# A change to a kernel

A Trainium2 kernel in Tile. Each change is traced through the code before it is run; then its result is given, and at the end why.

## The inputs

From the reference program:

~~~python
D_MODEL = 1024
BATCH = 1
SEQ = 256
DEPTH = 2
N_META = 16
EPS = 1e-6
GATE_CLAMP = 1.0 - 1e-6
CONV_DIM = D_MODEL // 2
CONV_K = 31
MLA_HEADS = D_MODEL // 128
Q_RANK = D_MODEL // 4
KV_RANK = D_MODEL // 8
NOPE_DIM = 64
ROPE_DIM = 32
V_DIM = 64
QK_DIM = NOPE_DIM + ROPE_DIM
ROPE_BASE = 10000.0
Q_BLOCK = 128
HGRN_HEADS = D_MODEL // 256
HGRN_DK = 128
HGRN_DV = (D_MODEL // 2) // HGRN_HEADS
HGRN_CHUNK = 64
D_FF = 4 * D_MODEL
N_BRANCH = 3
SPLIT_SIZES = (
    2 * CONV_DIM,
    Q_RANK,
    KV_RANK,
    ROPE_DIM,
    HGRN_HEADS * HGRN_DK,
    HGRN_HEADS * HGRN_DK,
    HGRN_HEADS * HGRN_DV,
    HGRN_HEADS * HGRN_DV,
    N_BRANCH * D_MODEL,
)
SPLIT_POINTS = tuple(int(s) for s in np.cumsum(SPLIT_SIZES)[:-1])
N_IN = int(sum(SPLIT_SIZES))
kernel_name = 'hybrid_conv_mla_hgrn2_block'
_drawn_inputs = setup_inputs
def setup_inputs(seed: int = 0) -> dict:
    key = jax.random.key(seed)
    ks = iter(jax.random.split(key, 32))
    def nrm(shape, scale):
        return jax.random.normal(next(ks), shape, jnp.float32) * scale
    def gain(shape):
        return 1.0 + 0.1 * nrm(shape, 1.0)
    D = D_MODEL
    return {
        'x': nrm((BATCH, SEQ, D), 1.0),
        'meta': nrm((N_META, D), 1.0),
        'norm1_g': gain((DEPTH, D)),
        'w_in': nrm((DEPTH, D, N_IN), D ** -0.5),
        'conv_w': nrm((DEPTH, CONV_K, CONV_DIM), CONV_K ** -0.5),
        'conv_b': nrm((DEPTH, CONV_DIM), 0.02),
        'conv_ln_g': gain((DEPTH, CONV_DIM)),
        'conv_ln_b': nrm((DEPTH, CONV_DIM), 0.02),
        'w_conv_out': nrm((DEPTH, CONV_DIM, D), CONV_DIM ** -0.5),
        'q_a_norm_g': gain((DEPTH, Q_RANK)),
        'w_uq': nrm((DEPTH, Q_RANK, MLA_HEADS * QK_DIM), Q_RANK ** -0.5),
        'kv_a_norm_g': gain((DEPTH, KV_RANK)),
        'w_ukv': nrm((DEPTH, KV_RANK, MLA_HEADS * (NOPE_DIM + V_DIM)), KV_RANK ** -0.5),
        'q_norm_g': gain((DEPTH, QK_DIM)),
        'k_norm_g': gain((DEPTH, QK_DIM)),
        'w_attn_out': nrm((DEPTH, MLA_HEADS * V_DIM, D), (MLA_HEADS * V_DIM) ** -0.5),
        'hgrn_lb_logits': nrm((DEPTH, HGRN_HEADS * HGRN_DK), 1.0),
        'hgrn_norm_g': gain((DEPTH, HGRN_HEADS * HGRN_DV)),
        'w_hgrn_out': nrm((DEPTH, HGRN_HEADS * HGRN_DV, D), (HGRN_HEADS * HGRN_DV) ** -0.5),
        'w_out': nrm((DEPTH, D, D), D ** -0.5),
        'norm2_g': gain((DEPTH, D)),
        'w_ff1': nrm((DEPTH, D, D_FF), D ** -0.5),
        'w_ff2': nrm((DEPTH, D_FF, D), D_FF ** -0.5),
    }
def setup_inputs(seed=0):
    import zlib
    import numpy as np
    out = dict(_drawn_inputs(seed))
    spreads = {}
    factors = {'conv_b': 3.347,
     'conv_ln_b': 6.706,
     'q_a_norm_g': 4.802,
     'kv_a_norm_g': 2.855,
     'q_norm_g': 4.829,
     'k_norm_g': 5.112}
    for name, (base, spread) in spreads.items():
        noise = np.random.default_rng([zlib.crc32(name.encode()), seed]).standard_normal(out[name].shape)
        drawn = base * np.exp(spread * noise) if base else spread * noise
        out[name] = jnp.asarray(drawn.astype(out[name].dtype))
    for name, factor in factors.items():
        out[name] = (out[name] * factor).astype(out[name].dtype)
    return out
~~~

## The kernel

This version passes the check below. Parts that the changes do not touch are left out, as marked.

~~~python
from contextlib import ExitStack, contextmanager
import numpy as np
import concourse.bass as bass
import concourse.tile as tile
from concourse import mybir
from concourse._compat import with_exitstack
from concourse.masks import make_identity
F32 = mybir.dt.float32
F32R = mybir.dt.float32r
BF16 = mybir.dt.bfloat16
U8 = mybir.dt.uint8
AF = mybir.ActivationFunctionType
ALU = mybir.AluOpType
AX = mybir.AxisListType
P = 128
D = 1024
SEQ = 256
NM = 16
L = SEQ + NM
DEPTH = 2
EPS = 1e-6
CLAMP = 1.0 - 1e-6
KD = D // P
CT = 4
CK = 31
NH = 8
NOPE = 64
ROPE = 32
QK = NOPE + ROPE
VD = 64
HH = 4
FF = 4 * D
KF = FF // P
AHEAD = 500
LAG, INTO = 3, 4
NGATE = 15
NLAT = 8
BRANCHES = (1, 2, 0)
ORDER = "cffiiggccc"
WIN = (0, NM, NM + P)
WROWS = (NM, P, P)
N_HEAD_TILES = 28
C_CONV, C_CQ, C_CKV, C_KR = 0, 1024, 1280, 1408
C_HQ, C_HF, C_HI, C_HG, C_GATE = 1440, 1952, 2464, 2976, 3488
def win_tiles():
    t = [("kr", 0, C_KR, ROPE), ("kv", 0, C_CKV, P)]
    t += [("cq", j, C_CQ + P * j, P) for j in range(2)]
    t += [("q", h, C_HQ + P * h, P) for h in range(HH)]
    groups = {"c": [[("gt", c, C_CONV + 512 + P * c, P), ("a", c, C_CONV + P * c, P)] for c in range(CT)]}
    for kind, c0 in (("f", C_HF), ("i", C_HI), ("g", C_HG)):
        groups[kind] = [[(kind, h, c0 + P * h, P) for h in (h0, h0 + 1)] for h0 in (0, 2)]
    for kind in ORDER:
        t += groups[kind].pop(0)
    for b in BRANCHES:
        t += [("gate", (b, m), C_GATE + D * b + P * m, P) for m in range(KD)]
    return t
PP = {}
_n = 0
for _name, _w in (("clg", CT), ("clb", CT), ("hng", HH), ("cw", CT * CK), ("n1g", KD), ("n2g", KD), ("cb", CT), ("qag", 2),
                  ("kvag", 1), ("lbz", HH), ("qcs", 1), ("kg", 1), ("krg", ROPE)):
    PP[_name] = (_n, _w)
    _n += _w
NPP = _n
NHALF = PP["n1g"][0]
CC = {}
_n = 0
for _name, _w in (("cs", L), ("tc", 3 * ROPE), ("ts", 3 * ROPE), ("causal", P),
                  ("mb", 2 * P), ("m8", P), ("m16", P), ("m32", P)):
    CC[_name] = (_n, _w)
    _n += _w
NCC = _n
@with_exitstack
def block_kernel(ctx, tc, xT_d, pp_d, cc_d, win_d, wuq_d, wukv_d, wbr_d, wout_d, wff1_d, wff2_d, out_d):
    nc = tc.nc
    pe, act, dve, pool = nc.tensor, nc.scalar, nc.vector, nc.gpsimd
    MUL, ADD, SUB = ALU.mult, ALU.add, ALU.subtract
    const = ctx.enter_context(tc.tile_pool(name="const", bufs=1))
    resid = ctx.enter_context(tc.tile_pool(name="resid", bufs=1))
    wsp = ctx.enter_context(tc.tile_pool(name="wsp", bufs=3))
    actp = ctx.enter_context(tc.tile_pool(name="actp", bufs=2))
    small = ctx.enter_context(tc.tile_pool(name="small", bufs=4))
    ps_acc = ctx.enter_context(tc.tile_pool(name="ps_acc", bufs=2, space=bass.MemoryType.PSUM))
    ps_mx = ctx.enter_context(tc.tile_pool(name="ps_mx", bufs=2, space=bass.MemoryType.PSUM))
    ps_hx = ctx.enter_context(tc.tile_pool(name="ps_hx", bufs=2, space=bass.MemoryType.PSUM))
    ps_pt = ctx.enter_context(tc.tile_pool(name="ps_pt", bufs=1, space=bass.MemoryType.PSUM))
    ps_sm = ctx.enter_context(tc.tile_pool(name="ps_sm", bufs=1, space=bass.MemoryType.PSUM))
    def fetch(src, n=1024):
        raw = wsp.tile([P, 1024], F32, name="wraw", tag="wraw")
        nc.sync.dma_start(out=raw[:, :n], in_=src[:, :n])
        return raw
    xT = resid.tile([P, KD, L], F32, name="xT")
    pp = const.tile([P, DEPTH, NPP], F32, name="pp")
    with tc.high_priority(offset=2 * AHEAD):
        nc.scalar.dma_start(out=pp, in_=pp_d)
        for j in range(4):
# ... lines 96 to 98 left out
    pph = const.tile([P, DEPTH, NHALF], F32, name="pph")
    dve.tensor_scalar(out=pph, in0=pp[:, :, :NHALF], scalar1=0.5, scalar2=None, op0=MUL)
    ident = const.tile([P, P], F32, name="ident")
    make_identity(nc, ident)
    ident4 = const.tile([P, ROPE], F32, name="ident4")
    for b in range(4):
        pool.tensor_copy(out=ident4[ROPE * b:ROPE * (b + 1), :], in_=ident[ROPE * b:ROPE * (b + 1), ROPE * b:ROPE * (b + 1)])
    ones = const.tile([P, P], F32, name="ones")
    pool.memset(ones, 1.0)
    pickl = const.tile([P, 2], F32, name="pickl")
# ... lines 109 to 112 left out
    selc = const.tile([P, 32], F32, name="selc")
    pool.memset(selc, 0.0)
    pool.memset(selc[:, 0:1], 1.0 / 512.0)
    mhalf = const.tile([P, 24], F32, name="mhalf")
    pool.memset(mhalf, -0.5)
    omean = const.tile([P, 1], F32, name="omean")
    pool.memset(omean, 1.0 / D)
    sel96 = const.tile([P, 2, 32], F32, name="sel96")
# ... lines 121 to 123 left out
    d0 = const.tile([P, L], F32, name="d0")
# ... lines 125 to 127 left out
    hpad = const.tile([P, CT, CK - 1 + L], F32, name="hpad")
    pool.memset(hpad[:, :, 0:CK - 1], 0.0)
    cs = const.tile([P, L], F32, name="cs")
    rope = const.tile([P, 2, 3, ROPE], F32, name="rope")
    own = const.tile([P, NH], F32, name="own")
    dve.reduce_sum(out=own, in_=ident.rearrange("p (h k) -> p h k", h=NH), axis=AX.X)
    spread8 = const.tile([NM, P], F32, name="spread8")
    pool.tensor_copy(out=spread8.rearrange("p (h k) -> p h k", h=NH), in_=ident[:NM, :NM].unsqueeze(1).broadcast_to([NM, NH, NM]))
    identb = const.tile([P, P], BF16, name="identb")
    causal = const.tile([P, P], BF16, name="causal")
    causal2 = const.tile([P, 2 * (NM + P)], BF16, name="causal2")
    pool.memset(causal2, 0.0)
    zeros = const.tile([P, P], BF16, name="zeros")
    pool.memset(zeros, 0.0)
    masks = const.tile([P, 5 * P], U8, name="masks")
    def load_constants(unit):
        nc.scalar.dma_start(out=cs, in_=cc_d[:, CC["cs"][0]:CC["cs"][0] + L])
        nc.scalar.dma_start(out=rope, in_=cc_d[:, CC["tc"][0]:CC["tc"][0] + 6 * ROPE])
        o = CC["causal"][0]
        stage = unit("stage").rearrange("p h t -> p (h t)")
        nc.scalar.dma_start(out=stage[:, :6 * P], in_=cc_d[:, o:o + 6 * P])
        pool.tensor_copy(out=causal, in_=stage[:, :P])
        for j in range(2):
            o = j * (NM + P) + NM
            pool.tensor_copy(out=causal2[:, o:o + P], in_=stage[:, :P])
        pool.tensor_copy(out=masks, in_=stage[:, P:6 * P])
        pool.tensor_copy(out=identb, in_=ident)
    mask_b = masks[:, 0:2 * P].rearrange("p (h t) -> p h t", h=2)
    mask_l = {8 << j: masks[:, (2 + j) * P:(3 + j) * P] for j in range(3)}
    def par(l, name, j=0, n=1):
        o = PP[name][0] + j
        return pp[:, l, o:o + n]
    def hpar(l, name, j=0, n=1):
        o = PP[name][0] + j
        return pph[:, l, o:o + n]
    def psum_acc():
        return ps_acc.tile([P, 512], F32, name="acc", tag="acc")
    def psum_mx():
        return ps_mx.tile([P, 512], F32, name="mx", tag="mx")
    def psum_hx():
        return ps_hx.tile([P, 512], F32, name="hx", tag="hx")
    def psum_pt():
        return ps_pt.tile([P, 512], F32, name="pt", tag="pt")
    def psum_sm():
        return ps_sm.tile([P, 512], F32, name="sm", tag="sm")
    newest, dense_mms, begun = {}, [], []
    def piece(src, raw=None):
        with tc.high_priority(offset=AHEAD):
            raw = raw or fetch(src)
            hi = wsp.tile([P, 1024], F32R, name="whi", tag="whi", bufs=4)
            cast = act.copy(out=hi, in_=raw)
            begun.append(len(dense_mms))
            if len(begun) > LAG:
                tc.add_manual_dep(cast.ins, dense_mms[begun[-1 - LAG] + INTO].name,
                                  mybir.DependencyInfo(mybir.DependencyClass.NoSync, mybir.DependencyReason.DATA), reason="lead")
            lo = wsp.tile([P, 1024], F32R, name="wlo", tag="wlo", bufs=4)
            newest["lo"] = dve.tensor_tensor(out=lo, in0=raw, in1=hi.bitcast(F32), op=SUB).ins
        return hi, lo
    def split(hi, lo, src):
        act.copy(out=hi, in_=src)
        dve.tensor_tensor(out=lo, in0=src, in1=hi.bitcast(F32), op=SUB)
    def mm3(out, whi, wlo, xhi, xlo, start, stop):
        dense_mms.append(pe.matmul(out, whi, xhi, start=start, stop=False).ins)
        pe.matmul(out, wlo, xhi, start=False, stop=False)
        pe.matmul(out, whi, xlo, start=False, stop=stop)
    @contextmanager
    def together():
        traced = nc.cur_bb.bb.instructions
        last = traced[-1]
        yield
        start = next(k for k in reversed(range(len(traced))) if traced[k] is last) + 1
        mms = [i for i in traced[start:] if i.engine == last_pe]
        for a, b in zip(mms, mms[1:]):
            tc.add_manual_dep(b, a.name, mybir.DependencyInfo(mybir.DependencyClass.NoSync, mybir.DependencyReason.DATA),
                              reason="together")
    last_pe = mybir.EngineType.PE
    def rsqrt(out, src, n):
        pool.tensor_tensor(out=out, in0=src, in1=mhalf[:out.shape[0], :n], op=ALU.pow)
    def spread_rows(r, dst, wins, t0):
        n = len(wins)
        dg = small.tile([P, 3, P], F32, name="dg", tag="dg", bufs=1)
        dve.tensor_tensor(
            out=dg[:, :n, :], in0=ident.unsqueeze(1).broadcast_to([P, n, P]),
            in1=r.unsqueeze(2).broadcast_to([P, n, P]), op=MUL)
        with together():
            for j, (w, a, b) in enumerate(wins):
                pe.matmul(dst[:, a - t0:b - t0], ones, dg[:, j, a - w:b - w], start=True, stop=True)
    WALL = ((0, 0, 128), (NM, 128, 144), (NM + P, 144, 272))
    def rms_spread(sq, wcol, wins, t0, rtile=None):
# ... lines 217 to 221 left out
        me = small.tile([P, 4], F32, name="me", tag="me")
        dve.tensor_scalar(out=me[:, :n], in0=sm[:, :n], scalar1=EPS, scalar2=None, op0=ADD)
        r = rtile if rtile is not None else small.tile([P, 4], F32, name="r", tag="r")
# ... lines 225 to 228 left out
    ssum = resid.tile([P, L], F32, name="ssum")
    wkr = resid.tile([P, KD, ROPE], F32, name="wkr")
    def add_square(dst, x, k):
        if k == 0:
            act.activation(out=dst, in_=x, func=AF.Square)
        else:
            n = x.shape[1]
            q = small.tile([P, L], F32, name="sqx", tag="sqx", bufs=1)
            act.activation(out=q[:, :n], in_=x, func=AF.Square)
            dve.tensor_tensor(out=dst, in0=dst, in1=q[:, :n], op=ADD)
    def scaled_input(l):
        return (actp.tile([P, KD, L], F32R, name="xghi", tag="ahi"), actp.tile([P, KD, L], F32R, name="xglo", tag="alo"))
    def scale_input(xg, l, k):
        ins = act.activation(out=xg[0][:, k, :], in_=xT[:, k, :], func=AF.Copy, scale=par(l, "n1g", k))
        dve.scalar_tensor_tensor(out=xg[1][:, k, :], in0=xT[:, k, :], scalar=par(l, "n1g", k),
                                 in1=xg[0][:, k, :].bitcast(F32), op0=MUL, op1=SUB)
        return ins
    lb = const.tile([P, 8, HH], F32, name="lb")
# ... lines 247 to 258 left out
    for l in range(DEPTH):
        last = l == DEPTH - 1
        T0 = NM if last else 0
        N = L - T0
# ... lines 263 to 269 left out
        hhi = actp.tile([P, KD, L], F32R, name="hhi", tag="ahi")
        hlo = actp.tile([P, KD, L], F32R, name="hlo", tag="alo")
        r1 = small.tile([P, 4], F32, name="r1", tag="r1", bufs=1)
        rb = rms_spread(ssum, omean, WALL, 0, rtile=r1)
        def normed(k):
            h32 = row("h32", "mr", 2)
            dve.scalar_tensor_tensor(out=h32, in0=xT[:, k, :], scalar=par(l, "n1g", k), in1=rb[:, :L], op0=MUL, op1=MUL)
            split(hhi[:, k, :], hlo[:, k, :], h32)
        mixer = tc.tile_pool(name=f"mixer{l}", bufs=1)
        mp = mixer.__enter__()
        t4p = tc.tile_pool(name=f"t4_{l}", bufs=7)
        t4 = t4p.__enter__()
        gpool = tc.tile_pool(name=f"gates{l}", bufs=NGATE)
        gp = gpool.__enter__()
        m2pool = tc.tile_pool(name=f"m2_{l}", bufs=1)
        m2p = m2pool.__enter__()
        rowpool = tc.tile_pool(name=f"row_{l}", bufs=1)
        rowp = rowpool.__enter__()
        def unit(name, dt=F32):
            return t4.tile([P, HH, L], dt, name=name, tag="u")
        hwpool = tc.tile_pool(name=f"hw_{l}", bufs=3)
        hwp = hwpool.__enter__()
        def pair(name):
            return hwp.tile([P, 2, L], F32, name=name, tag="hw")
        def half(name, tag, bufs):
            return m2p.tile([P, 512], F32, name=name, tag=tag, bufs=bufs)
        def row(name, tag, bufs):
            return rowp.tile([P, L], F32, name=name, tag=tag, bufs=bufs)
# ... lines 298 to 303 left out
        by_head = lambda t: t.rearrange("p (h t) -> p h t", h=HH)
        tiles = win_tiles()
        def win_acc(j, n0):
            hi, lo = piece(win_d[l, j], first["kv"] if l == 0 and j == 1 else None)
            xh, xl = xg if j < NLAT else (hhi, hlo)
            ps = psum_hx() if j < NLAT and j % 2 == 0 else psum_acc()
            for k in range(KD):
                o = k * P
                mm3(ps[:, :L - n0], hi[:, o:o + P], lo[:, o:o + P], xh[:, k, n0:], xl[:, k, n0:],
                    k == 0, k == KD - 1)
            return ps
# ... lines 315 to 322 left out
        def rope_keys(j):
            with tc.high_priority(offset=AHEAD):
                raw = first["kr"] if l == 0 else fetch(win_d[l, j], KD * ROPE)
                by_term = raw[:, :KD * ROPE].rearrange("p (k j) -> p k j", k=KD)
                dve.tensor_tensor(out=wkr, in0=by_term, in1=par(l, "n1g", 0, KD).unsqueeze(2).broadcast_to([P, KD, ROPE]), op=MUL)
            ps = psum_hx()
            for k in range(KD):
                b = k % 4 * ROPE
                pe.matmul(ps[b:b + ROPE, :L], wkr[:, k, :], xT[:, k, :], start=(k < 4), stop=(k >= 4))
            act.copy(out=krT, in_=ps[:, :L])
        def head_tile(j):
            kind, i, _, _ = tiles[j]
            if kind == "kr":
                rope_keys(j)
                return
            n0 = T0 if kind in ("q", "g") else 0
            ps = win_acc(j, n0)[:, :L - n0]
            with tc.high_priority(offset=200):
                take(kind, i, ps, n0)
# ... lines 342 to 373 left out
        scr = [actp.tile([P, 2, HH, L], F32, name=f"scr{t}", tag=t) for t in ("ahi", "alo")]
# ... lines 375 to 377 left out
        def latent_steps():
# ... lines 379 to 391 left out
            ra = mp.tile([P, 4, 6], F32, name="ra")
# ... lines 393 to 400 left out
            kr = mp.tile([P, 4, 3, ROPE], F32, name="kr")
            krr = mp.tile([P, 3, 2, ROPE], F32, name="krr")
            dve.tensor_tensor(out=kr[:, 0], in0=sm[:, 32:32 + 3 * ROPE].rearrange("p (w j) -> p w j", w=3),
                              in1=r1[:, 0:3].unsqueeze(2).broadcast_to([P, 3, ROPE]), op=MUL)
            krs = mp.tile([P, 2, 3], F32, name="krs")
# ... lines 406 to 440 left out
            rq = mp.tile([P, 2, 3, NH], F32, name="rq")
# ... lines 442 to 453 left out
            kvm = m2p.tile([P, 2, NH, NM], F32R, name="kvm", tag="k", bufs=3)
# ... lines 455 to 458 left out
            rcs = small.tile([P, 1], F32, name="rcs", tag="rcs")
            dve.tensor_copy(out=rcs, in_=rcm[:, 0:1])
            mla.update(qT=qT, kT=kT, vv=vv, rq=rq)
            for w in range(3):
# ... lines 463 to 481 left out
                ks = small.tile([P, 4, NH], F32, name="ks", tag="ks")
# ... lines 483 to 501 left out
        def attention_steps():
# ... lines 503 to 508 left out
            def finish(w, po):
                r = rows(w)
                split(ybhi[:, :, WIN[w]:WIN[w] + r], yblo[:, :, WIN[w]:WIN[w] + r], po[:, :, :r])
            maxs = {w: small.tile([P, 4, NH], F32, name="mxs", tag="mxs") for w in qtiles}
            metas = {w: small.tile([P, NH, NM], F32, name="pm", tag="pm", bufs=2) for w in (1, 2)}
# ... lines 514 to 546 left out
            def scores(w, hs):
                nk, n = WIN[w] + P, len(hs)
                s = psum_mx()
                out = [s[:, j * nk:(j + 1) * nk] for j in range(n)]
                if n == 2:
                    pe.matmul(s[:, :2 * nk], identb, causal2, start=True, stop=False)
                for j, (h, sh) in enumerate(zip(hs, out)):
                    pe.matmul(sh, qT[h // 4][:, h % 4, WIN[w]:WIN[w] + P], kT[h // 4][:, h % 4, :nk],
                              start=(n == 1), stop=(j == 1))
                if n == 1:
                    pe.matmul(out[0][:, nk - P:], identb, causal, start=False, stop=True)
                return out
# ... lines 559 to 589 left out
            def turned(w, c, pt, a, b):
                if (w, c) not in pts_of:
                    pts_of[w, c] = half("pts", "at", 2)
                act.copy(out=pts_of[w, c][:, a:b], in_=pt[:, a:b])
            def values(w, c):
                pts = pts_of[w, c]
                if c is None:
                    return meta_values(w, pts)
                if c == 0:
                    po_of[w] = by_pair(psum_sm())
                    pe.matmul(po_of[w], zeros, causal.unsqueeze(1).broadcast_to([P, NH // 2, P]), start=True, stop=False)
                by_key = pts[:, :2 * w * P].rearrange("p (h w t) -> p h w t", h=2, w=w)
                for kw in range(w):
# ... lines 603 to 608 left out
            def meta_values(w, ptm):
                for c in range(NH // 2):
                    pe.matmul(po_of[w][:, c, :], vv[0][:, c * P:(c + 1) * P], ptm[:, :P], start=False, stop=(c == NH // 2 - 1))
                state["whole"] = w
# ... lines 613 to 615 left out
            for i in range(-2, nu + 2):
                yield
                now = scored = None
                with together():
                    if 0 <= i < nu:
                        now = turn(*units[i], ready.pop(i))
                    elif i == nu:
                        pt = psum_pt()
                        pe.transpose(pt[:, :P], metas[2].rearrange("p h k -> p (h k)"), ident)
                        now = (2, None, pt, 0, P)
                    for wc in due:
                        values(*wc)
                    due = []
                    if i + 2 < nu:
                        scored = scores(*units[i + 2])
                if now is not None:
                    turned(*now)
                    if now[1] is None or i >= nu or units[i][1][-1] % 2 == 1:
                        due = [now[:2]]
                if scored is not None:
                    ready[i + 2] = weights(*units[i + 2], scored)
                if "whole" in state:
                    w = state.pop("whole")
                    finish(w, po_of[w])
        def hgrn_steps():
            yield after("f", HH - 1)
            if l == 1:
                for h in range(HH):
                    dve.tensor_scalar(out=kk[:, h, :], in0=kk[:, h, :], scalar1=lb[:, 7, h:h + 1], scalar2=None, op0=MUL)
            for hp in range(2):
                lf = pair("lf")
                lff = lf.rearrange("p h t -> p (h t)")
                dve.tensor_scalar(out=lf, in0=kk[:, 2 * hp:2 * hp + 2, :], scalar1=CLAMP, scalar2=None, op0=ALU.min)
                with tc.issue_after(sig["f"].ins):
                    sig["ln"] = act.activation(out=lff, in_=lff, func=AF.Ln, scale=-1.0, bias=1.0)
                for h in range(2):
                    dve.tensor_tensor_scan(out=bb[:, 2 * hp + h, :], data0=d0, data1=lf[:, h, :], initial=0.0, op0=MUL, op1=ADD)
            yield
            at = {w: by_head(half(f"at{w}", "h", 6)) for w in (1, 2)}
            for w in (1, 2):
                pool.memset(at[w], 0.0)
            own32 = lambda h: slice(ROPE * h, ROPE * h + NM)
            at[0] = mp.tile([P, NM], F32, name="at0")
            atm = mp.tile([P, SEQ], F32, name="atm")
            vmeta = half("vmeta", "h", 6)
            for t in (at[0], atm, vmeta):
                pool.memset(t, 0.0)
            atx = by_head(half("atx", "h", 6))
            flat2 = lambda t: t.rearrange("p h t -> p (h t)")
            et = small.tile([P, 6, HH], F32, name="et", tag="et", bufs=1)
            for hp in range(2):
                hs2 = slice(2 * hp, 2 * hp + 2)
                kk2, qq2, bb2 = kk[:, hs2, :], qq[:, hs2, :], bb[:, hs2, :]
                blk = lambda t, n: flat2(t).rearrange("p (b n) -> p b n", n=n)
                dd, ep, en = pair("dd"), pair("ep"), pair("en")
                b8 = blk(bb2, 8)
                dve.tensor_tensor(out=blk(dd, 8), in0=b8, in1=b8[:, :, 3:4].broadcast_to([P, 68, 8]), op=SUB)
                act.activation(out=flat2(ep), in_=flat2(dd), func=AF.Exp)
                act.activation(out=flat2(en), in_=flat2(dd), func=AF.Exp, scale=-1.0)
                dve.tensor_tensor(out=flat2(ep), in0=flat2(qq2), in1=flat2(ep), op=MUL)
                dve.tensor_tensor(out=flat2(en), in0=flat2(kk2), in1=flat2(en), op=MUL)
                ps = psum_hx().rearrange("p (w h t) -> p w h t", w=2, h=2)
                for w in (1, 2):
                    for h in range(2):
                        pe.matmul(ps[:, w - 1, h, :], en[:, h, WIN[w]:WIN[w] + P], ep[:, h, WIN[w]:WIN[w] + P],
                                  start=True, stop=True)
                for w in (1, 2):
                    dve.copy_predicated(out=at[w][:, hs2, :], mask=mask_b, data=ps[:, w - 1, :, :])
                if not last:
                    ps0 = psum_hx()
                    for h in range(2):
                        o = own32(2 * hp + h)
                        pe.matmul(ps0[o, :NM], en[:, h, :NM], ep[:, h, :NM], start=True, stop=True)
                    for h in range(2):
                        o = own32(2 * hp + h)
                        dve.copy_predicated(out=at[0][o, :], mask=mask_b[o, 0, o], data=ps0[o, :NM])
                yield
                for hs in (8, 16, 32):
                    o = 0 if hs == 8 else NM
                    nb = (L - o) // (2 * hs)
                    vb = lambda t: t[:, :, o:].rearrange("p h (b n) -> p h b n", n=2 * hs)
                    dl, ql, kl = pair("dl"), pair("ql"), pair("kl")
                    pool.memset(kl, 0.0)
                    dve.tensor_tensor(out=vb(dl), in0=vb(bb2), in1=vb(bb2)[:, :, :, hs - 1:hs].broadcast_to([P, 2, nb, 2 * hs]), op=SUB)
                    act.activation(out=vb(dl)[:, :, :, hs:], in_=vb(dl)[:, :, :, hs:], func=AF.Exp)
                    act.activation(out=vb(dl)[:, :, :, :hs], in_=vb(dl)[:, :, :, :hs], func=AF.Exp, scale=-1.0)
                    qlc = ql[:, :, :nb * hs].rearrange("p h (b n) -> p h b n", n=hs)
                    dve.tensor_tensor(out=qlc, in0=vb(qq2)[:, :, :, hs:], in1=vb(dl)[:, :, :, hs:], op=MUL)
                    dve.tensor_tensor(out=vb(kl)[:, :, :, :hs], in0=vb(kk2)[:, :, :, :hs], in1=vb(dl)[:, :, :, :hs], op=MUL)
                    ps = psum_hx()[:, :256].rearrange("p (w h t) -> p w h t", w=2, h=2)
                    for w in (1, 2):
                        q0 = (WIN[w] - o) // 2
                        for h in range(2):
                            pe.matmul(ps[:, w - 1, h, :], kl[:, h, WIN[w]:WIN[w] + P], ql[:, h, q0:q0 + 64],
                                      start=True, stop=True)
                    for w in (1, 2):
                        dve.copy_predicated(
                            out=flat2(at[w][:, hs2, :]).rearrange("p (b n) -> p b n", n=2 * hs)[:, :, hs:],
                            mask=mask_l[hs].rearrange("p (b n) -> p b n", n=hs),
                            data=flat2(ps[:, w - 1, :, :]).rearrange("p (b n) -> p b n", n=hs))
                    if hs == 8 and not last:
                        ps0 = psum_hx()
                        for h in range(2):
                            pe.matmul(ps0[own32(2 * hp + h), :8], kl[:, h, 0:NM], ql[:, h, 0:8], start=True, stop=True)
                        for h in range(2):
                            o = own32(2 * hp + h)
                            dve.copy_predicated(out=at[0][o, 8:16], mask=mask_l[8][o, o.start // 2:o.start // 2 + 8],
                                                data=ps0[o, 0:8])
                    yield
                q1, k1 = pair("q1"), pair("k1")
                act.activation(out=flat2(q1), in_=flat2(bb2), func=AF.Exp)
                ends = (15, 79, 143, 207, 271)
                for j in (1, 2, 3):
                    dve.tensor_copy(out=et[:, j, hs2], in_=q1[:, :, ends[j]])
                dve.tensor_tensor(out=et[:, 4, hs2], in0=et[:, 1, hs2], in1=et[:, 2, hs2], op=MUL)
                dve.tensor_tensor(out=et[:, 5, hs2], in0=et[:, 4, hs2], in1=et[:, 3, hs2], op=MUL)
                vb = lambda t: t[:, :, NM:].rearrange("p h (b n) -> p h b n", n=64)
                dve.tensor_tensor(out=vb(k1), in0=vb(bb2)[:, :, :, 63:64].broadcast_to([P, 2, 4, 64]), in1=vb(bb2), op=SUB)
                dve.tensor_tensor(out=k1[:, :, :NM], in0=bb2[:, :, NM - 1:NM].broadcast_to([P, 2, NM]), in1=bb2[:, :, :NM], op=SUB)
                act.activation(out=flat2(k1), in_=flat2(k1), func=AF.Exp)
                dve.tensor_tensor(out=flat2(q1), in0=flat2(q1), in1=flat2(qq2), op=MUL)
                dve.tensor_tensor(out=flat2(k1), in0=flat2(k1), in1=flat2(kk2), op=MUL)
                ps = psum_hx()[:, :256].rearrange("p (w h t) -> p w h t", w=2, h=2)
                for w in (1, 2):
                    for h in range(2):
                        pe.matmul(ps[:64, w - 1, h, :], k1[:, h, WIN[w]:WIN[w] + 64], q1[:, h, WIN[w] + 64:WIN[w] + P],
                                  start=True, stop=True)
                for w in (1, 2):
                    act.copy(out=at[w][:64, hs2, 64:], in_=ps[:64, w - 1, :, :])
                yield
                qm = pair("qm")
                bc = lambda j: et[:, j, hs2].unsqueeze(2).broadcast_to([P, 2, 64])
                pool.tensor_copy(out=qm[:, :, 16:80], in_=q1[:, :, 16:80])
                dve.tensor_tensor(out=qm[:, :, 80:144], in0=q1[:, :, 80:144], in1=bc(1), op=MUL)
                dve.tensor_tensor(out=qm[:, :, 144:208], in0=q1[:, :, 144:208], in1=bc(4), op=MUL)
                dve.tensor_tensor(out=qm[:, :, 208:272], in0=q1[:, :, 208:272], in1=bc(5), op=MUL)
                ps = psum_hx()
                with together():
                    for h in range(2):
                        pe.matmul(ps[own32(2 * hp + h), :SEQ], k1[:, h, :NM], qm[:, h, NM:], start=True, stop=True)
                for h in range(2):
                    o = own32(2 * hp + h)
                    act.copy(out=atm[o, :], in_=ps[o, :SEQ])
                dve.tensor_tensor(out=k1[:, :, 16:80], in0=k1[:, :, 16:80], in1=bc(2), op=MUL)
                dve.tensor_tensor(out=q1[:, :, 208:272], in0=q1[:, :, 208:272], in1=bc(3), op=MUL)
                ps = psum_hx()[:, :256].rearrange("p (h t) -> p h t", h=2)
                for h in range(2):
                    pe.matmul(ps[:, h, :], k1[:, h, 16:144], q1[:, h, 144:272], start=True, stop=True)
                act.copy(out=atx[:, hs2, :], in_=ps)
                yield
            yield after("i", HH - 1)
            vtok = {w: half(f"vtok{w}", "h", 6) for w in (1, 2)}
            pss = [psum_hx(), psum_hx(), psum_mx()]
            with together():
                for w in (1, 2):
                    for h in range(HH):
                        pe.transpose(pss[w - 1][:, h * P:(h + 1) * P], vt[:, h, WIN[w]:WIN[w] + P], ident)
                for h in range(HH):
                    pe.matmul(pss[2][own32(h), :P], vt[:, h, :NM], ident, start=True, stop=True)
            for w in (1, 2):
                act.activation(out=vtok[w], in_=pss[w - 1], func=AF.Copy, scale=0.5)
            for h in range(HH):
                act.activation(out=vmeta[own32(h), h * P:(h + 1) * P], in_=pss[2][own32(h), :P], func=AF.Copy, scale=0.5)
            yield
            rp = small.tile([P, 4], F32, name="rp", tag="rp", bufs=1)
# ... lines 781 to 784 left out
            for w in qtiles:
                r = rows(w)
                ps = psum_hx()
                with together():
                    if w == 0:
                        pe.matmul(ps[:r], at[0], vmeta, start=True, stop=True)
                    else:
                        pe.matmul(ps, atm[:, WIN[w] - NM:WIN[w] - NM + P], vmeta, start=True, stop=False)
                        for h in range(HH):
                            hc = slice(h * P, (h + 1) * P)
                            pe.matmul(ps[:, hc], at[w][:, h, :], vtok[w][:, hc], start=False, stop=(w == 1 and h == HH - 1))
                        for h in range(HH if w == 2 else 0):
                            hc = slice(h * P, (h + 1) * P)
                            pe.matmul(ps[:, hc], atx[:, h, :], vtok[1][:, hc], start=False, stop=(h == HH - 1))
                yield after("g", HH - 1)
                on = half("on", "k", 3)
                ss = small.tile([P, 3, HH], F32, name="ss", tag="ss")
                act.activation(out=on[:r], in_=ps[:r], func=AF.Square)
                dve.reduce_sum(out=ss[:r, 0, :], in_=on[:r].rearrange("p (h t) -> p h t", h=HH), axis=AX.X)
                dve.tensor_scalar(out=ss[:r, 1, :], in0=ss[:r, 0, :], scalar1=rp[:r, w:w + 1], scalar2=EPS, op0=MUL, op1=ADD)
                pool.tensor_tensor(out=ss[:r, 2, :], in0=ss[:r, 1, :], in1=mhalf[:r, :HH], op=ALU.pow)
                dve.tensor_scalar(out=ss[:r, 2, :], in0=ss[:r, 2, :], scalar1=r1[:r, w:w + 1], scalar2=None, op0=MUL)
                dve.tensor_tensor(out=on[:r].rearrange("p (h t) -> p h t", h=HH),
                                  in0=ps[:r].rearrange("p (h t) -> p h t", h=HH),
                                  in1=ss[:r, 2, :].unsqueeze(2).broadcast_to([r, HH, P]), op=MUL)
                pt = psum_hx().rearrange("p (h t) -> p h t", h=HH)
                for h in range(HH):
                    pe.transpose(pt[:, h, :r], on[:r, h * P:(h + 1) * P], ident[:r, :r])
                yt = by_head(half("yt", "k", 3))
                dve.tensor_tensor(out=yt[:, :, :r], in0=pt[:, :, :r], in1=sgt[:, :, WIN[w]:WIN[w] + r], op=MUL)
                split(ychi[:, :, WIN[w]:WIN[w] + r], yclo[:, :, WIN[w]:WIN[w] + r], yt[:, :, :r])
                yield
        def conv_steps():
            acc = mp.tile([P, CT, L], F32, name="cacc")
            for c in range(CT):
# ... lines 820 to 824 left out
                for k in range(1, CK):
                    with tc.issue_after(newest["lo"]):
                        dve.scalar_tensor_tensor(out=a, in0=hpad[:, c, T0 + k:T0 + k + N], scalar=hpar(l, "cw", c * CK + k), in1=a,
                                                 op0=MUL, op1=ADD)
                    yield
            def channel_mean(src):
                part = psum_mx()
                with together():
                    for c in (3, 2, 1, 0):
                        pe.matmul(part[32 * c:32 * c + 32, :N], selc, src[:, c, :N], start=True, stop=True)
                t = row("cmean", "mr", 2)
                act.copy(out=t[:, :N], in_=part[:, :N])
                return t
# ... lines 838 to 862 left out
        def gate_tile(i):
            ps = win_acc(N_HEAD_TILES + i, T0)
            gates[i] = gp.tile([P, L], F32, name="gate", tag="gate")
            act.activation(out=gates[i][:, :N], in_=ps[:, :N], func=AF.Tanh, scale=0.5)
        def merge_tile(i):
# ... lines 868 to 883 left out
            if b == 2:
                if m == 0:
                    mix["hi"] = actp.tile([P, KD, L], F32R, name="mhi", tag="ahi")
                    mix["lo"] = actp.tile([P, KD, L], F32R, name="mlo", tag="alo")
# ... lines 888 to 896 left out
        after = lambda kind, i: head_index[kind, i]
# ... lines 898 to 918 left out
        ffn = tc.tile_pool(name=f"ffn{l}", bufs=1)
        fp = ffn.__enter__()
        xhi = actp.tile([P, KD, L], F32R, name="xhi", tag="ahi")
        xlo = actp.tile([P, KD, L], F32R, name="xlo", tag="alo")
# ... lines 923 to 938 left out
        r2 = fp.tile([P, L], F32, name="r2")
        dve.tensor_scalar(out=r2[:, :N], in0=rb2[:, :N], scalar1=1.0 / D, scalar2=EPS, op0=MUL, op1=ADD)
        dve.reciprocal(out=r2[:, :N], in_=r2[:, :N])
        fhi = fp.tile([P, KF, L], F32R, name="fhi")
        flo = fp.tile([P, KF, L], F32R, name="flo")
        for c in range(KF // 2):
            for s in range(2):
                m = 2 * c + s
                ahi, alo = piece(wff1_d[l, m])
                ps = psum_acc() if m % 2 == 0 else psum_hx()
                for k in range(KD):
                    o = k * P
                    mm3(ps[:, :N], ahi[:, o:o + P], alo[:, o:o + P], xhi[:, k, T0:], xlo[:, k, T0:], k == 0, k == KD - 1)
                rl = fp.tile([P, L], F32, name="rl", tag="rl", bufs=3)
# ... lines 953 to 956 left out
        for m in range(KD):
            ps = psum_acc() if m % 2 == 0 else psum_hx()
            for k in range(KF):
                if k % 8 == 0:
# ... lines 961 to 963 left out
            t = fp.tile([P, L], F32, name="t", tag="rl", bufs=3)
            dve.tensor_tensor(out=t[:, :N], in0=ps[:, :N], in1=r2[:, :N], op=MUL)
            dve.tensor_tensor(out=xT[:, m, T0:], in0=xT[:, m, T0:], in1=t[:, :N], op=ADD)
            if last:
                nc.scalar.dma_start(out=out_d[:, m, :], in_=xT[:, m, NM:])
            else:
                if m == 0:
                    xg = scaled_input(l + 1)
                scale_input(xg, l + 1, m)
                add_square(ssum, xT[:, m, :], m)
        ffn.__exit__(None, None, None)
def _constants():
    f32 = np.float32
    half = ROPE // 2
    pos = np.arange(L, dtype=f32)
    inv = (f32(10000.0) ** (-np.arange(half, dtype=f32) / f32(half))).astype(f32)
    ang = (pos[:, None] * inv[None, :]).astype(f32)
    cos, sin = np.cos(ang).astype(f32), np.sin(ang).astype(f32)
    c = np.zeros((P, NCC), f32)
    cs = np.ones((P, L), f32)
    cs[64:80] = cos.T
    cs[80:96] = cos.T
    cs[96:112] = -sin.T
    cs[112:128] = sin.T
    c[:, CC["cs"][0]:CC["cs"][0] + L] = cs
    for w in range(3):
        rows = slice(WIN[w], WIN[w] + P)
        o = CC["tc"][0] + w * ROPE
        c[:, o:o + half], c[:, o + half:o + ROPE] = cos[rows], cos[rows]
        o = CC["ts"][0] + w * ROPE
        c[:, o:o + half], c[:, o + half:o + ROPE] = -sin[rows], sin[rows]
    s, t = np.arange(P)[:, None], np.arange(P)[None, :]
    c[:, CC["causal"][0]:CC["causal"][0] + P] = np.where(t <= s, 0.0, -1e30)
    base = ((s // 8 == t // 8) & (s <= t)).astype(f32)
    c[:, CC["mb"][0]:CC["mb"][0] + 2 * P] = np.tile(base, (1, 2))
    for hs in (8, 16, 32):
        m = ((s // (2 * hs) == t // (2 * hs)) & (s % (2 * hs) < hs)).astype(f32)
        m = m[:, (np.arange(P) % (2 * hs)) >= hs]
        o = CC[f"m{hs}"][0]
        c[:, o:o + P] = np.tile(m, (1, 2))
    return c
def _pack(w, kt, cols):
    lead = w.shape[:-2]
    n = len(lead)
    c = w.shape[-1] // cols
    a = w.reshape(lead + (kt, P, c, cols))
    a = a.transpose(tuple(range(n)) + (n + 2, n + 1, n, n + 3))
    return np.ascontiguousarray(a.reshape(lead + (c, P, kt * cols)))
def _layout(i):
    a = {k: np.asarray(v) for k, v in i.items()}
    x = np.concatenate([a["meta"], a["x"][0]], axis=0)
    xT = x.T.reshape(KD, P, L).transpose(1, 0, 2)
    pp = np.ones((P, DEPTH, NPP), np.float32)
    def put(name, v):
        o, n = PP[name]
        pp[:, :, o:o + n] = v
    cols = lambda v: v.reshape(DEPTH, -1, P).transpose(2, 0, 1)
    put("n1g", cols(a["norm1_g"]))
    put("n2g", cols(a["norm2_g"]))
# ... lines 1023 to 1029 left out
    qg = a["q_norm_g"]
    put("qcs", np.concatenate([qg, qg[:, 80:96], qg[:, 64:80]], axis=1).T[:, :, None])
    pp[:NOPE, :, PP["kg"][0]] = a["k_norm_g"][:, :NOPE].T
    put("cw", a["conv_w"].transpose(0, 2, 1).reshape(DEPTH, CT, P, CK).transpose(2, 0, 1, 3).reshape(P, DEPTH, CT * CK))
    put("krg", np.broadcast_to(a["k_norm_g"][None, :, NOPE:], (P, DEPTH, ROPE)))
    w_in = a["w_in"]
    parts = []
    for _, _, c, n in win_tiles():
        t = _pack(w_in[:, :, c:c + n], KD, n)
        parts.append(np.pad(t, ((0, 0), (0, 0), (0, 0), (0, KD * (P - n)))))
    win = np.concatenate(parts, axis=1)
    uq = a["w_uq"].reshape(DEPTH, 256, NH, QK)
    uq = np.concatenate([uq, uq[..., 80:96], uq[..., 64:80]], axis=3).reshape(DEPTH, 256, NH * P)
    wuq = _pack(uq, 2, 512)
    ukv = a["w_ukv"].reshape(DEPTH, P, NH, NOPE + VD)
    wukv = np.ascontiguousarray(np.concatenate([ukv[..., :NOPE].reshape(DEPTH, P, 512), ukv[..., NOPE:].reshape(DEPTH, P, 512)], axis=2))
    names = ("w_conv_out", "w_attn_out", "w_hgrn_out")
    br = np.concatenate([_pack(a[names[b]], 4, P) for b in BRANCHES], axis=1)
    wbr = br.reshape(DEPTH, 3 * KD // 2, 2, P, 4 * P).transpose(0, 1, 3, 2, 4).reshape(DEPTH, 3 * KD // 2, P, 1024)
    wout = _pack(a["w_out"], KD, P)
    wff1 = _pack(a["w_ff1"], KD, P)
    wff2 = _pack(a["w_ff2"], KF, P).reshape(DEPTH, KD, P, 4, 1024).transpose(0, 1, 3, 2, 4)
    out = [xT, pp, _constants(), win, wuq, wukv, wbr, wout, wff1, wff2]
    return [np.ascontiguousarray(o) for o in out]
def kernel(**inputs):
    import concourse.bacc as _bacc
# ... lines 1056 to 1059 left out
    for n, v in zip(names, _layout(inputs)):
        arrays[f"in_{n}_dram"] = v
        args.append(nc.dram_tensor(f"in_{n}_dram", v.shape, mybir.dt.from_np(v.dtype), kind="ExternalInput").ap())
    args.append(nc.dram_tensor("out_0_dram", (P, KD, SEQ), F32, kind="ExternalOutput").ap())
# ... lines 1064 to 1069 left out
~~~

## The check

Each version is built for the chip and then run in the instruction-level simulator with its race detector on. The run must end, and the outputs must be finite and agree with the reference within bounds. A version can fail by a data race, a semaphore race, a deadlock, NaN or inf, wrong values, a read of memory that it has not written, or a refusal by the build. The simulator fills memory that was never written with NaN and refuses most reads of bytes that still belong to an earlier tile. Tile gives a tile its slot at its first write; tiles of one tag take their slots in the order in which the code first writes them, while other ready work may be reordered; a deadlock over slots is found when the kernel is built.

## Change 1, to the kernel above

~~~diff
--- before.py
+++ after.py
@@ -65,7 +65,7 @@
 CC = {}
 _n = 0
 for _name, _w in (("cs", L), ("tc", 3 * ROPE), ("ts", 3 * ROPE), ("causal", P),
-                  ("mb", 2 * P), ("m8", P), ("m16", P), ("m32", P)):
+                  ("mb", P), ("m8", P // 2), ("m16", P // 2)):
     CC[_name] = (_n, _w)
     _n += _w
 NCC = _n
@@ -139,21 +139,22 @@
     pool.memset(causal2, 0.0)
     zeros = const.tile([P, P], BF16, name="zeros")
     pool.memset(zeros, 0.0)
-    masks = const.tile([P, 5 * P], U8, name="masks")
+    masks = const.tile([P, 2 * P], U8, name="masks")
     def load_constants(unit):
         nc.scalar.dma_start(out=cs, in_=cc_d[:, CC["cs"][0]:CC["cs"][0] + L])
         nc.scalar.dma_start(out=rope, in_=cc_d[:, CC["tc"][0]:CC["tc"][0] + 6 * ROPE])
         o = CC["causal"][0]
         stage = unit("stage").rearrange("p h t -> p (h t)")
-        nc.scalar.dma_start(out=stage[:, :6 * P], in_=cc_d[:, o:o + 6 * P])
+        nc.scalar.dma_start(out=stage[:, :3 * P], in_=cc_d[:, o:o + 3 * P])
         pool.tensor_copy(out=causal, in_=stage[:, :P])
         for j in range(2):
             o = j * (NM + P) + NM
             pool.tensor_copy(out=causal2[:, o:o + P], in_=stage[:, :P])
-        pool.tensor_copy(out=masks, in_=stage[:, P:6 * P])
+        pool.tensor_copy(out=masks, in_=stage[:, P:3 * P])
         pool.tensor_copy(out=identb, in_=ident)
-    mask_b = masks[:, 0:2 * P].rearrange("p (h t) -> p h t", h=2)
-    mask_l = {8 << j: masks[:, (2 + j) * P:(3 + j) * P] for j in range(3)}
+    by_block = lambda t, n: t.rearrange("p (w h t) -> p w h t", w=2, h=2, t=n)
+    mask_b = by_block(masks[:, 0:P], 32)
+    mask_l = {8 << j: by_block(masks[:, P + 64 * j:P + 64 * (j + 1)], 16) for j in range(2)}
     def par(l, name, j=0, n=1):
         o = PP[name][0] + j
         return pp[:, l, o:o + n]
@@ -651,16 +652,18 @@
                 for h in range(2):
                     dve.tensor_tensor_scan(out=bb[:, 2 * hp + h, :], data0=d0, data1=lf[:, h, :], initial=0.0, op0=MUL, op1=ADD)
             yield
-            at = {w: by_head(half(f"at{w}", "h", 6)) for w in (1, 2)}
-            for w in (1, 2):
-                pool.memset(at[w], 0.0)
+            both = m2p.tile([P, 2, HH, P], F32, name="at12", tag="at12")
+            pool.memset(both, 0.0)
+            near = m2p.tile([P, 2, 2, 2, 32], F32, name="near", tag="near")
+            pool.memset(near, 0.0)
+            at = {w: both[:, w - 1] for w in (1, 2)}
             own32 = lambda h: slice(ROPE * h, ROPE * h + NM)
             at[0] = mp.tile([P, NM], F32, name="at0")
             atm = mp.tile([P, SEQ], F32, name="atm")
-            vmeta = half("vmeta", "h", 6)
+            vmeta = half("vmeta", "h", 4)
             for t in (at[0], atm, vmeta):
                 pool.memset(t, 0.0)
-            atx = by_head(half("atx", "h", 6))
+            atx = by_head(half("atx", "h", 4))
             flat2 = lambda t: t.rearrange("p h t -> p (h t)")
             et = small.tile([P, 6, HH], F32, name="et", tag="et", bufs=1)
             for hp in range(2):
@@ -674,13 +677,14 @@
                 act.activation(out=flat2(en), in_=flat2(dd), func=AF.Exp, scale=-1.0)
                 dve.tensor_tensor(out=flat2(ep), in0=flat2(qq2), in1=flat2(ep), op=MUL)
                 dve.tensor_tensor(out=flat2(en), in0=flat2(kk2), in1=flat2(en), op=MUL)
-                ps = psum_hx().rearrange("p (w h t) -> p w h t", w=2, h=2)
-                for w in (1, 2):
-                    for h in range(2):
-                        pe.matmul(ps[:, w - 1, h, :], en[:, h, WIN[w]:WIN[w] + P], ep[:, h, WIN[w]:WIN[w] + P],
-                                  start=True, stop=True)
-                for w in (1, 2):
-                    dve.copy_predicated(out=at[w][:, hs2, :], mask=mask_b, data=ps[:, w - 1, :, :])
+                ps = by_block(psum_hx()[:, :P], 32)
+                with together():
+                    for w in (1, 2):
+                        for h in range(2):
+                            for g in range(4):
+                                t = slice(WIN[w] + 32 * g, WIN[w] + 32 * g + 32)
+                                pe.matmul(ps[32 * g:32 * g + 32, w - 1, h, :], en[:, h, t], ep[:, h, t], start=True, stop=True)
+                dve.copy_predicated(out=near[:, hp], mask=mask_b, data=ps)
                 if not last:
                     ps0 = psum_hx()
                     for h in range(2):
@@ -688,38 +692,45 @@
                         pe.matmul(ps0[o, :NM], en[:, h, :NM], ep[:, h, :NM], start=True, stop=True)
                     for h in range(2):
                         o = own32(2 * hp + h)
-                        dve.copy_predicated(out=at[0][o, :], mask=mask_b[o, 0, o], data=ps0[o, :NM])
+                        dve.copy_predicated(out=at[0][o, :], mask=mask_b[o, 0, 0, :NM], data=ps0[o, :NM])
                 yield
                 for hs in (8, 16, 32):
                     o = 0 if hs == 8 else NM
                     nb = (L - o) // (2 * hs)
                     vb = lambda t: t[:, :, o:].rearrange("p h (b n) -> p h b n", n=2 * hs)
                     dl, ql, kl = pair("dl"), pair("ql"), pair("kl")
-                    pool.memset(kl, 0.0)
+                    if hs < 32:
+                        pool.memset(kl, 0.0)
                     dve.tensor_tensor(out=vb(dl), in0=vb(bb2), in1=vb(bb2)[:, :, :, hs - 1:hs].broadcast_to([P, 2, nb, 2 * hs]), op=SUB)
                     act.activation(out=vb(dl)[:, :, :, hs:], in_=vb(dl)[:, :, :, hs:], func=AF.Exp)
                     act.activation(out=vb(dl)[:, :, :, :hs], in_=vb(dl)[:, :, :, :hs], func=AF.Exp, scale=-1.0)
                     qlc = ql[:, :, :nb * hs].rearrange("p h (b n) -> p h b n", n=hs)
                     dve.tensor_tensor(out=qlc, in0=vb(qq2)[:, :, :, hs:], in1=vb(dl)[:, :, :, hs:], op=MUL)
                     dve.tensor_tensor(out=vb(kl)[:, :, :, :hs], in0=vb(kk2)[:, :, :, :hs], in1=vb(dl)[:, :, :, :hs], op=MUL)
-                    ps = psum_hx()[:, :256].rearrange("p (w h t) -> p w h t", w=2, h=2)
-                    for w in (1, 2):
-                        q0 = (WIN[w] - o) // 2
-                        for h in range(2):
-                            pe.matmul(ps[:, w - 1, h, :], kl[:, h, WIN[w]:WIN[w] + P], ql[:, h, q0:q0 + 64],
-                                      start=True, stop=True)
-                    for w in (1, 2):
-                        dve.copy_predicated(
-                            out=flat2(at[w][:, hs2, :]).rearrange("p (b n) -> p b n", n=2 * hs)[:, :, hs:],
-                            mask=mask_l[hs].rearrange("p (b n) -> p b n", n=hs),
-                            data=flat2(ps[:, w - 1, :, :]).rearrange("p (b n) -> p b n", n=hs))
+                    step, nq = (2, 32) if hs == 32 else (1, 16)
+                    ps = by_block(psum_hx()[:, :4 * nq], nq)
+                    with together():
+                        for w in (1, 2):
+                            q0 = (WIN[w] - o) // 2
+                            for h in range(2):
+                                for g in range(0, 4, step):
+                                    t, q = WIN[w] + 32 * g, q0 + 16 * g
+                                    pe.matmul(ps[32 * g:32 * g + 32, w - 1, h, :], kl[:, h, t:t + 32], ql[:, h, q:q + nq],
+                                              start=True, stop=True)
+                    if hs == 32:
+                        for g in (0, 2):
+                            s32 = slice(32 * g, 32 * g + 32)
+                            act.copy(out=both[s32, :, hs2, 32 * g + 32:32 * g + 64], in_=ps[s32])
+                    else:
+                        bn = lambda t, n: t.rearrange("p w h (b n) -> p (w h b) n", n=n)
+                        dve.copy_predicated(out=bn(near[:, hp], 2 * hs)[:, :, hs:], mask=bn(mask_l[hs], hs), data=bn(ps, hs))
                     if hs == 8 and not last:
                         ps0 = psum_hx()
                         for h in range(2):
                             pe.matmul(ps0[own32(2 * hp + h), :8], kl[:, h, 0:NM], ql[:, h, 0:8], start=True, stop=True)
                         for h in range(2):
                             o = own32(2 * hp + h)
-                            dve.copy_predicated(out=at[0][o, 8:16], mask=mask_l[8][o, o.start // 2:o.start // 2 + 8],
+                            dve.copy_predicated(out=at[0][o, 8:16], mask=mask_l[8][o, 0, 0, 0:8],
                                                 data=ps0[o, 0:8])
                     yield
                 q1, k1 = pair("q1"), pair("k1")
@@ -740,8 +751,7 @@
                     for h in range(2):
                         pe.matmul(ps[:64, w - 1, h, :], k1[:, h, WIN[w]:WIN[w] + 64], q1[:, h, WIN[w] + 64:WIN[w] + P],
                                   start=True, stop=True)
-                for w in (1, 2):
-                    act.copy(out=at[w][:64, hs2, 64:], in_=ps[:64, w - 1, :, :])
+                act.copy(out=both[:64, :, hs2, 64:], in_=ps[:64])
                 yield
                 qm = pair("qm")
                 bc = lambda j: et[:, j, hs2].unsqueeze(2).broadcast_to([P, 2, 64])
@@ -763,8 +773,12 @@
                     pe.matmul(ps[:, h, :], k1[:, h, 16:144], q1[:, h, 144:272], start=True, stop=True)
                 act.copy(out=atx[:, hs2, :], in_=ps)
                 yield
+            for g in range(4):
+                s32 = slice(32 * g, 32 * g + 32)
+                act.copy(out=both[s32, :, :, s32].rearrange("p w (a h) t -> p w a h t", a=2),
+                         in_=near[s32].rearrange("p a w h t -> p w a h t"))
             yield after("i", HH - 1)
-            vtok = {w: half(f"vtok{w}", "h", 6) for w in (1, 2)}
+            vtok = {w: half(f"vtok{w}", "h", 4) for w in (1, 2)}
             pss = [psum_hx(), psum_hx(), psum_mx()]
             with together():
                 for w in (1, 2):
@@ -994,13 +1008,12 @@
         c[:, o:o + half], c[:, o + half:o + ROPE] = -sin[rows], sin[rows]
     s, t = np.arange(P)[:, None], np.arange(P)[None, :]
     c[:, CC["causal"][0]:CC["causal"][0] + P] = np.where(t <= s, 0.0, -1e30)
-    base = ((s // 8 == t // 8) & (s <= t)).astype(f32)
-    c[:, CC["mb"][0]:CC["mb"][0] + 2 * P] = np.tile(base, (1, 2))
-    for hs in (8, 16, 32):
+    s, t = s % 32, np.arange(32)[None, :]
+    c[:, CC["mb"][0]:CC["mb"][0] + P] = np.tile(((s // 8 == t // 8) & (s <= t)).astype(f32), (1, 4))
+    for hs in (8, 16):
         m = ((s // (2 * hs) == t // (2 * hs)) & (s % (2 * hs) < hs)).astype(f32)
-        m = m[:, (np.arange(P) % (2 * hs)) >= hs]
         o = CC[f"m{hs}"][0]
-        c[:, o:o + P] = np.tile(m, (1, 2))
+        c[:, o:o + P // 2] = np.tile(m[:, (np.arange(32) % (2 * hs)) >= hs], (1, 4))
     return c
 def _pack(w, kt, cols):
     lead = w.shape[:-2]
~~~

### Trace

**Step 1. The hunks.**
- `CC`: `mb` shrinks to 128 columns, `m8` and `m16` to 64, and `m32` is removed.
- `masks` becomes `[P, 256]` U8 and the stage DMA moves 384 columns. `mask_b` is `[P,2,2,32]`; `mask_l[8]` and `mask_l[16]` are `[P,2,2,16]`.
- New tiles: `both` `[P,2,4,128]` (tag `at12`) and `near` `[P,2,2,2,32]` (tag `near`). Tag `h` goes from 6 to 4 slots.
- 8-block stage: 16 matmuls of 32×32 into one `hx` bank, then one `copy_predicated` into `near[:, hp]`.
- Meta mask slices change.
- Stages hs = 8, 16, 32 use 32-row matmuls. The `kl` memset is dropped for hs = 32, and ScalarE copies write into `both`.
- The 64-block copy is merged into one.
- Four new copies move `near` into the diagonal blocks of `both`.
- `_constants` builds masks on `s % 32`.

**Step 2. Constants.** `causal`, `mb`, `m8` and `m16` are adjacent: 128+128+64+64 = 384 = `3 * P`, the width of the DMA. `masks` takes `stage[:, P:3 * P]`, so `mb` is 0:128, `m8` 128:192 and `m16` 192:256, as in `P + 64 * j`. The causal mask is written before `s, t` are rebound. For hs = 8 the kept columns are 8–15 and 24–31; for hs = 16 they are 16–31. Sixteen columns tiled 4 times make 64. The layout agrees.

**Step 3. Slots and space.** Do 4 slots of tag `h` suffice? The printed users are `vmeta`, `atx`, `vtok1` and `vtok2`, all live until the output matmuls: four tiles. Before the change there were these four plus `at1` and `at2`, six in six slots, so the count matches the old constant. Other users of `h` may lie in omitted lines. Space per partition: `h` falls 12288 → 8192 B, `both` adds 4096 B, `near` adds 1024 B and `masks` falls 640 → 256 B. The net is +640 B. The total cannot be formed from the printed lines.

**Step 4. 8-block stage.** For w = 1, g = 0, `t` is 16:48; for w = 2, g = 3, `t` is 240:272, inside L = 272. `en[:, h, t]` is `[128,32]`, so M = 32, N = 32 and the output starts at partition 0, 32, 64 or 96. The Trainium skill, "TensorE: Matmul & The Clock Gate", states that the output's start partition is the column tile, at 0/32/64/96. All these matmuls use K = 128, so no two row tiles share the bank. Each has `start=True, stop=True` and nothing accumulates. The Trainium skill, "PSUM — Partial Sum Buffer", states that `first_mm` clears bits and not data, so earlier blocks survive. Four quadrants × four (w, h) pairs fill all 128 × 128 elements that `data=ps` reads. The mask `(s // 8 == t // 8) & (s <= t)` on local indices is the diagonal 32-block of the old `base`. Unmasked places keep the zero of `pool.memset(near, 0.0)`.

**Step 5. hs = 8 and 16.** With hs = 8, o = 0 and nb = 17, so `ql` holds 136 columns. For w = 1, q0 = 8: g = 0 reads `ql` 8:24, blocks 1 and 2, tokens 24–31 and 40–47, local columns 8–15 and 24–31 of tokens 16:48. For w = 2, g = 3, q = 72+48 = 120, ending at 136. With hs = 16, o = 16 and nb = 8, so there are 128 columns; w = 2, g = 3 reads 112:128, block 7, tokens 256–271, against `kl` 240:272. Is the lower half of `kl` written? `if hs < 32: pool.memset(kl, 0.0)` covers it. `bn(near[:, hp], 16)[:, :, 8:]` is `[P,8,8]` against mask and data `[P,8,8]`; for hs = 16 all are `[P,4,16]`. The merges `(w h b)` run over contiguous bytes. Out and mask are SBUF tensors that both start at partition 0, and only `data` is in PSUM.

**Step 6. hs = 32 without the memset.** Which columns of `kl` are written? `vb(kl)[:, :, :, :hs]` with o = 16 writes 16:48, 80:112, 144:176 and 208:240. The matmuls run g = 0, 2: w = 1 reads t = 16:48 and 80:112, and w = 2 reads 144:176 and 208:240. The sets are identical, so no stale byte is read. `ql` has nb = 4, 128 columns: q = 0, 32, 64, 96 with nq = 32, blocks 0 to 3. Block 1 is tokens 112:144, local columns 96:128, and the copy for g = 2 writes `both[64:96, :, hs2, 96:128]`. For g = 0 it writes columns 32:64. The copies read `ps[0:32]` and `ps[64:96]`, the two written quadrants only. The old `m32` was all ones on exactly these blocks, which makes a plain copy equivalent. With the memset gone, the wait for the slot passes to the VectorE write of `kl`, which Tile tracks.

**Step 7. Meta masks.** For head 3, `o` is 96:112, local rows 0–15. The old `mask_b[o, 0, o]` was the 16×16 diagonal piece; the new `mask_b[o, 0, 0, :NM]` holds local columns 0–15, the same pattern. `mask_l[8][o, 0, 0, 0:8]` is columns 8–15, set for local rows 0–7, as the old slice at `o.start // 2` was. Out, mask and data start on the same partition.

**Step 8. Assembly of `both`.** `both[:64, :, hs2, 64:]` and `ps[:64]` are both `[64,2,2,64]`. The final copy maps `near[s32]` (a, w, h, t) to head `2a + h`, window w, columns `s32`. These regions are disjoint from those of step 6 and the 64-block. Blocks below the diagonal keep the zero of `pool.memset(both, 0.0)`. Is the operand shape legal? The input has four free dims with steps w 64, a 128, h 32, t 1, which merge to three. The output has steps 512, 256, 128, 1, where (w a h) merges to 8 steps of 128. The Trainium skill, "SBUF — State Buffer", describes operands in a 4-D tensor layout; the limit for a ScalarE copy is not stated, and a small doubt stays. The copies precede the matmuls on `at[w][:, h, :]` in the code, and all touch the tile `both`, so Tile orders them.

**Step 9. `together()` blocks.** Each chains only its own matmuls in code order. Their inputs and the `hx` slot depend on earlier work alone. `ps0` is first written after `ps`, and the reader of `ps` needs nothing from `ps0`, so two slots turn over as before. No cycle forms.

**Step 10. Weighing.** No fault follows from the printed lines. The riskiest new access is the read of `kl` at hs = 32 with no memset, closed by `for g in range(0, 4, step)` with step 2, which reads only written columns. The remaining risks are a build refusal over the extra 640 B or the four-dim copy. The version is expected to pass.

Verdict before the run: it passes the check (chance of passing: 80 in 100).

### Result

The version passed the check. It also gave the right result on a Trainium2 chip.

## Why change 1 passed

A near version read memory that it had not written, or went out of bounds:

~~~text
RuntimeError: Attempt to read data for psum tensor hx_1163 (id: 45) accessed memory that's potentially conflicting with
  - hx_987 (line 168, id: 36)
~~~

From that version to this one (the hunks that bear on the fault; 10 others are left out):

~~~diff
--- before.py
+++ after.py
@@ -675,13 +678,12 @@
                 dve.tensor_tensor(out=flat2(ep), in0=flat2(qq2), in1=flat2(ep), op=MUL)
                 dve.tensor_tensor(out=flat2(en), in0=flat2(kk2), in1=flat2(en), op=MUL)
-                ps = psum_hx().rearrange("p (w h t) -> p w h t", w=2, h=2)
+                ps = by_block(psum_hx()[:, :P], 32)
                 with together():
                     for w in (1, 2):
                         for h in range(2):
                             for g in range(4):
-                                o, t = slice(32 * g, 32 * g + 32), slice(WIN[w] + 32 * g, WIN[w] + 32 * g + 32)
-                                pe.matmul(ps[o, w - 1, h, o], en[:, h, t], ep[:, h, t], start=True, stop=True)
-                for w in (1, 2):
-                    dve.copy_predicated(out=at[w][:, hs2, :], mask=mask_b, data=ps[:, w - 1, :, :])
+                                t = slice(WIN[w] + 32 * g, WIN[w] + 32 * g + 32)
+                                pe.matmul(ps[32 * g:32 * g + 32, w - 1, h, :], en[:, h, t], ep[:, h, t], start=True, stop=True)
+                dve.copy_predicated(out=near[:, hp], mask=mask_b, data=ps)
                 if not last:
                     ps0 = psum_hx()
@@ -705,6 +708,6 @@
                     dve.tensor_tensor(out=qlc, in0=vb(qq2)[:, :, :, hs:], in1=vb(dl)[:, :, :, hs:], op=MUL)
                     dve.tensor_tensor(out=vb(kl)[:, :, :, :hs], in0=vb(kk2)[:, :, :, :hs], in1=vb(dl)[:, :, :, :hs], op=MUL)
-                    ps = psum_hx()[:, :256].rearrange("p (w h t) -> p w h t", w=2, h=2)
                     step, nq = (2, 32) if hs == 32 else (1, 16)
+                    ps = by_block(psum_hx()[:, :4 * nq], nq)
                     with together():
                         for w in (1, 2):
@@ -712,12 +715,14 @@
                             for h in range(2):
                                 for g in range(0, 4, step):
-                                    t, q = WIN[w] + 32 * g, 16 * g
-                                    pe.matmul(ps[32 * g:32 * g + 32, w - 1, h, q:q + nq], kl[:, h, t:t + 32],
-                                              ql[:, h, q0 + q:q0 + q + nq], start=True, stop=True)
-                    for w in (1, 2):
-                        dve.copy_predicated(
-                            out=flat2(at[w][:, hs2, :]).rearrange("p (b n) -> p b n", n=2 * hs)[:, :, hs:],
-                            mask=mask_l[hs].rearrange("p (b n) -> p b n", n=hs),
-                            data=flat2(ps[:, w - 1, :, :]).rearrange("p (b n) -> p b n", n=hs))
+                                    t, q = WIN[w] + 32 * g, q0 + 16 * g
+                                    pe.matmul(ps[32 * g:32 * g + 32, w - 1, h, :], kl[:, h, t:t + 32], ql[:, h, q:q + nq],
+                                              start=True, stop=True)
+                    if hs == 32:
+                        for g in (0, 2):
+                            s32 = slice(32 * g, 32 * g + 32)
+                            act.copy(out=both[s32, :, hs2, 32 * g + 32:32 * g + 64], in_=ps[s32])
+                    else:
+                        bn = lambda t, n: t.rearrange("p w h (b n) -> p (w h b) n", n=n)
+                        dve.copy_predicated(out=bn(near[:, hp], 2 * hs)[:, :, hs:], mask=bn(mask_l[hs], hs), data=bn(ps, hs))
                     if hs == 8 and not last:
                         ps0 = psum_hx()
~~~

The change replaces matmuls that wrote all 128 partitions by 32-row blocks, so every read of their PSUM output must keep to what the blocks write. The deciding rule comes from the check and the message: most reads of bytes that still belong to an earlier tile are refused.

The near version wrote only the diagonal, `ps[o, w - 1, h, o]`: four 32×32 blocks, a quarter of each 128×128 pair. It then read `data=ps[:, w - 1, :, :]` whole. The other three quarters still held an earlier `hx` tile, which fits "`hx_1163` … potentially conflicting with `hx_987`". The message names no instruction; this read is likely the one, being first in code order, and the `hs` stages had the same gap. In the original kernel that read was protected by matmuls that filled all 128 partitions and columns.

Here `ps = by_block(psum_hx()[:, :P], 32)` packs the blocks: 4 quadrants × 4 (w, h) pairs × 32 columns fill the 128 columns that `data=ps` reads. For hs = 8 and 16, `psum_hx()[:, :4 * nq]` gives 64 columns, all written. For hs = 32 only quadrants 0 and 2 are written, and `for g in (0, 2)` with `in_=ps[s32]` reads just those.

The near version on a chip: not run.

The trace in hindsight. The forecast was right. Steps 4 and 6 decided it by matching PSUM reads to written blocks. Step 5 left that count out for hs = 8 and 16; it holds at 64 columns.

Step 5 has one false phrase, "lower half of `kl`": VectorE writes `:hs`, and the half that only the memset covers is `hs:`. The numbers recount correctly.

Step 10 named the `kl` read as riskiest; the near run points to PSUM coverage instead.

Step 3 rested on left-out lines for other users of tag `h` and the space total, and step 8 left the four-dim copy open. The pass settles all three: four slots suffice, the extra 640 B fit, and the copy builds and ran correctly on the chip.

To carry over. When a full-tile matmul is split into 32-row blocks, list the partitions and columns that the blocks write and compare them with every read of that PSUM tile. The `data` operand of a `copy_predicated` should be counted whole, whatever its mask selects.
